# A change to a kernel

A Trainium2 kernel in raw Bass. Each change is traced through the code before it is run; then its result is given, and at the end why.

## The inputs

From the reference program:

~~~python
D_MODEL = 1024
BATCH = 1
SEQ = 1024
DEPTH = 1
ATTN_HEADS = 16
ATTN_KV_HEADS = 4
ATTN_HEAD_DIM = 64
ATTN_GROUPS = ATTN_HEADS // ATTN_KV_HEADS
ATTN_WIDTH = ATTN_HEADS * ATTN_HEAD_DIM
ATTN_KV_WIDTH = ATTN_KV_HEADS * ATTN_HEAD_DIM
WINDOW = 128
ATTN_BLOCK = 128
MLSTM_HEADS = 8
MLSTM_QK_DIM = 64
MLSTM_V_DIM = 128
MLSTM_QK_WIDTH = MLSTM_HEADS * MLSTM_QK_DIM
MLSTM_V_WIDTH = MLSTM_HEADS * MLSTM_V_DIM
MLSTM_CHUNK = 64
CONV_WIDTH = 4
FORGET_BIAS_LO = 3.0
FORGET_BIAS_HI = 6.0
M_INIT = -1e30
RMS_EPS = 1e-6
SPLIT_SIZES = (ATTN_WIDTH, ATTN_KV_WIDTH, ATTN_KV_WIDTH, ATTN_WIDTH,
               MLSTM_QK_WIDTH, MLSTM_QK_WIDTH, MLSTM_V_WIDTH, MLSTM_HEADS, MLSTM_HEADS,
               MLSTM_V_WIDTH, MLSTM_V_WIDTH, D_MODEL, D_MODEL)
SPLIT_IDX = tuple(sum(SPLIT_SIZES[:i + 1]) for i in range(len(SPLIT_SIZES) - 1))
PROJ_WIDTH = sum(SPLIT_SIZES)
F_GATE_OFFSET = sum(SPLIT_SIZES[:8])
kernel_name = 'hybrid_swa_sink_mlstm_gated_merge'
def setup_inputs(seed: int = 0) -> dict:
    key = jax.random.key(seed)
    ks = jax.random.split(key, 12)
    nrm = jax.random.normal
    x = nrm(ks[0], (BATCH, SEQ, D_MODEL), jnp.float32)
    norm_w = 1.0 + 0.02 * nrm(ks[1], (DEPTH, D_MODEL), jnp.float32)
    w_in = nrm(ks[2], (DEPTH, D_MODEL, PROJ_WIDTH), jnp.float32) * (D_MODEL ** -0.5)
    b_in = 0.01 * nrm(ks[3], (DEPTH, PROJ_WIDTH), jnp.float32)
    b_in = b_in.at[:, F_GATE_OFFSET:F_GATE_OFFSET + MLSTM_HEADS].add(
        jnp.linspace(FORGET_BIAS_LO, FORGET_BIAS_HI, MLSTM_HEADS, dtype=jnp.float32))
    attn_sinks = 0.5 * nrm(ks[4], (DEPTH, ATTN_HEADS), jnp.float32)
    conv_w = nrm(ks[5], (DEPTH, CONV_WIDTH, 2 * MLSTM_QK_WIDTH), jnp.float32) * (CONV_WIDTH ** -0.5)
    conv_b = 0.01 * nrm(ks[6], (DEPTH, 2 * MLSTM_QK_WIDTH), jnp.float32)
    mlstm_norm_w = 1.0 + 0.02 * nrm(ks[7], (DEPTH, MLSTM_V_WIDTH), jnp.float32)
    w_branch_attn = nrm(ks[8], (DEPTH, ATTN_WIDTH, D_MODEL), jnp.float32) * (ATTN_WIDTH ** -0.5)
    w_branch_mlstm = nrm(ks[9], (DEPTH, MLSTM_V_WIDTH, D_MODEL), jnp.float32) * (MLSTM_V_WIDTH ** -0.5)
    w_out = nrm(ks[10], (DEPTH, D_MODEL, D_MODEL), jnp.float32) * (D_MODEL ** -0.5)
    final_norm_w = 1.0 + 0.02 * nrm(ks[11], (D_MODEL,), jnp.float32)
    return {'x': x, 'norm_w': norm_w, 'w_in': w_in, 'b_in': b_in, 'attn_sinks': attn_sinks,
            'conv_w': conv_w, 'conv_b': conv_b, 'mlstm_norm_w': mlstm_norm_w,
            'w_branch_attn': w_branch_attn, 'w_branch_mlstm': w_branch_mlstm,
            'w_out': w_out, 'final_norm_w': final_norm_w}
def setup_inputs(seed=0):
    import zlib
    import numpy as np
    out = dict(_drawn_inputs(seed))
    spreads = {}
    factors = {'norm_w': 6.757,
     'attn_sinks': 200.0,
     'conv_b': 64.0,
     'mlstm_norm_w': 110.849,
     'final_norm_w': 22.621}
    for name, (base, spread) in spreads.items():
        noise = np.random.default_rng([zlib.crc32(name.encode()), seed]).standard_normal(out[name].shape)
        drawn = base * np.exp(spread * noise) if base else spread * noise
        out[name] = __import__('jax').numpy.asarray(drawn.astype(out[name].dtype))
    for name, factor in factors.items():
        out[name] = (out[name] * factor).astype(out[name].dtype)
    return out
~~~

## The kernel

This version passes the check below. Parts that the changes do not touch are left out, as marked.

~~~python
import concourse.bass as bass
from concourse import mybir
from contextlib import ExitStack
F32 = mybir.dt.float32
F32R = mybir.dt.float32r
BF16 = mybir.dt.bfloat16
I8 = mybir.dt.int8
ALU = mybir.AluOpType
ACT = mybir.ActivationFunctionType
AXX = mybir.AxisListType.X
ds = bass.ds
P = 128
D = 1024
T = 1024
KT = D // P
NB = T // P
HEADS, KV, HD = 16, 4, 64
GR = HEADS // KV
MH, MK, MV = 8, 64, 128
PAIRS = MH // 2
EPS = 1e-6
NEG = -1e30
BANK = 512
KB = 1024
# ... lines 25 to 27 left out
R_NORM, R_MNORM, R_CONVW, R_CONVB, ROWS = 68, 76, 84, 116, 124
STD_TILES, BA, BM, BO = 5, 5, 13, 21
GATES = 1
TERMS = 3
MMS = 2 * KT * TERMS
KH = KT // 2
PRODUCT = KH * TERMS
PAIR = 7 * PRODUCT
WPAIRS = 32
OPAIRS = NB // 2
# ... lines 38 to 48 left out
def later(i):
# ... lines 50 to 66 left out
def build(nc, x, norm_w, w_in, b_in, sinks, conv_w, conv_b, mnorm_w, wba, wbm, w_out, fnorm_w, out):
    ctx = ExitStack()
    with ctx:
        def sem(name):
            return ctx.enter_context(nc.semaphore(name))
        BASE = 16512
        H_AT = BASE
        W_AT = H_AT + 112 * KB
        EV_AT = W_AT + 34 * KB
        M_AT = EV_AT + 8 * KB
        kept = [M_AT + 43744]
        def at(name, offset, shape, dt=F32):
            return nc.alloc_sbuf_tensor_at(name, shape, dt, offset=offset)
# ... lines 80 to 100 left out
        o11, o_s2, o12, o22, o_s3, o_s1, o_s4 = [h_block(name, n) for n, name in
                                                  enumerate(("o11", "o_s2", "o12", "o22", "o_s3", "o_s1", "o_s4"))]
        def h_full(name, n, part):
            return at(name, H_AT + 16 * KB * n + 8 * KB * part, [P, KH, BANK])
# ... lines 105 to 111 stand in the diff
        w22 = at("w22", W_AT + 6 * KB, [P, KH, P])
        t1 = at("t1", W_AT + 8 * KB, [P, KH, P])
        t2 = at("t2", W_AT + 10 * KB, [P, KH, P])
# ... lines 115 to 119 left out
        ring0, ring1 = ring(0, 26), ring(1, 30)
        w_raw = [at(f"w_raw{s}", W_AT + 4 * KB * s, [P, KT, P]) for s in range(2)]
        w_hi = [at(f"w_hi{s}", W_AT + o * KB, [P, KT, P], F32R) for s, o in enumerate((16, 8, 24))]
# ... lines 123 to 132 stand in the diff
        g_f = at("g_f", M_AT + 4096, [MH, T])
        f12 = at("f12", M_AT + 8224, [P, KH, BANK])
        s4_sum = at("s4_sum", M_AT + 20512, [P, KH, BANK])
# ... lines 136 to 173 left out
        merged = at("merged", M_AT, [P, KT, T])
        o_t2 = at("o_t2", M_AT + 32768, [P, KH, P])
        x_more = at("x_more", M_AT + 35488, [P, 2, T])
# ... lines 177 to 190 left out
        sumsq = sb("sumsq", [P, 2 * NB])
# ... lines 192 to 202 left out
        pair_decay = sb("pair_decay", [P, NB])
        pair_norm = sb("pair_norm", [P, 2])
        den = sb("den", [P, 2])
# ... lines 206 to 211 stand in the diff
        FRESH = 6
        X = [4, 5, 6, 7]
        O_BANKS = [(4, 5, 6, 7), (2, 3, 0, 1)]
# ... lines 215 to 219 left out
        scr_if = nc.dram_tensor("gates_scratch", [2, MH, T], F32).ap()
        scr_end = nc.dram_tensor("ends_scratch", [2, MH * NB, 1], F32).ap()
        scr_before = nc.dram_tensor("before_scratch", [MH, NB], F32).ap()
# ... lines 223 to 229 stand in the diff
        vectors_in = sem("vectors_in")
        x_in = [sem(f"x_in{t}") for t in range(NB)]
        gate_slot_clear = sem("gate_slot_clear")
        w_in_sem = [sem(f"w_landed{s}") for s in range(2)]
        w_split = sem("w_split")
        tile_done = sem("tile_done")
# ... lines 236 to 269 left out
        sum_made = sem("sum_made")
        w1_hi = sem("w1_hi")
        w2_hi = sem("w2_hi")
        w3_hi = sem("w3_hi")
        w4_hi = sem("w4_hi")
        w5_hi = sem("w5_hi")
        w6_hi = sem("w6_hi")
        w7_hi = sem("w7_hi")
        w1_ready = sem("w1_ready")
        w2_ready = sem("w2_ready")
        w3_ready = sem("w3_ready")
        w4_ready = sem("w4_ready")
        w5_ready = sem("w5_ready")
        w6_ready = sem("w6_ready")
        w7_ready = sem("w7_ready")
        p1_done = sem("p1_done")
        p2_done = sem("p2_done")
        p3_done = sem("p3_done")
        p4_done = sem("p4_done")
        p5_done = sem("p5_done")
        p6_done = sem("p6_done")
        p7_done = sem("p7_done")
        a_copied = sem("a_copied")
        b_out = sem("b_out")
        c_out = sem("c_out")
        c11_out = sem("c11_out")
        c12_out = sem("c12_out")
        c21_out = sem("c21_out")
        c22_out = sem("c22_out")
# ... lines 299 to 352 left out
        wo_sum = sem("wo_sum")
        wo_stored = sem("wo_stored")
        um_free = sem("um_free")
        wo_again = [sem(f"wo_again{n}") for n in range(3)]
        wo_hi_ready = sem("wo_hi_ready")
        wo_split = sem("wo_split")
        merged_ready = sem("merged_ready")
        merged_rest = sem("merged_rest")
        res_sumsq = sem("res_sumsq")
        res_var = sem("res_var")
        res_root = sem("res_root")
        y_ready = sem("y_ready")
        y_out = [sem(f"y_out{s}") for s in range(2)]
        passed = sem("passed")
        sp_passed = sem("sp_passed")
# ... lines 368 to 375 stand in the diff
            return q_T[:, j, token_half(h)]
        def z_dest(j, h):
# ... lines 378 to 383 stand in the diff
            return mz[:, j, token_half(h)]
        def ua_part(k):
# ... lines 386 to 397 left out
        block = ctx.enter_context(nc.Block())
# ... lines 399 to 401 left out
        x_rows = x.rearrange("(t p) d -> p t d", p=P)
        wo_rows = w_out.rearrange("(k p) n -> p k n", p=P)
        out_rows = out.rearrange("(t p) d -> p t d", p=P)
        @block.sync
        def _(sp):
            for t in range(4):
                sp.dma_start(xs[:, t, :], x_rows[:, t, :]).then_inc(x_in[t], 16)
            for row, src in ((R_Q, b_in[0:MI0]), (R_O, b_in[MO0:GM0 + D]), (R_NORM, norm_w),
                             (R_MNORM, mnorm_w), (R_CONVB, conv_b)):
                rows = src.shape[0] // P
# ... lines 412 to 520 left out
            sp.wait_ge(p3_done, WPAIRS)
            u_block(2, scr_m, UM_f[:, 2, 1], um_in)
            def weights(t0, tiles):
                cols = [c if isinstance(c, int) else sp.snap(c) for _, _, c in tiles]
                need = [n if isinstance(n, int) else sp.snap(n) for n in (t0 + j - 1 for j, _, _ in tiles)]
                for (j, src, _), c, n in zip(tiles, cols, need):
                    sp.wait_ge(w_split, n)
                    sp.sem_inc(sp_passed, 1)
                    s = slot(BA + j)
                    sp.dma_start(w_raw[s][:], src[:, :, ds(c, P)]).then_inc(w_in_sem[s], 16)
# ... lines 531 to 533 left out
            def output_weights():
                sp.wait_ge(tile_done, BM)
# ... lines 536 to 574 stand in the diff
            sp.wait_ge(v_out, 16 * 2)
            sp.wait_ge(ga_out, 16 * KV)
            sp.wait_ge(gm_out, 16 * PAIRS)
        @block.gpsimd
        def _(pool):
# ... lines 580 to 664 left out
            for j in range(2):
                s = slot(BA + j)
                pool.wait_ge(first_w_hi, j + 1)
                if j == 0:
                    pool.wait_ge(p2_done, WPAIRS)
                if j == 1:
                    pool.wait_ge(ua_ready, KT)
                nc.gpsimd.tensor_tensor(flat(w_lo[s][:]), flat(w_raw[s][:]), flat(w_hi[s][:]).bitcast(F32), ALU.subtract)\
                    .then_inc(w_split, 1)
            def split_tiles(i):
                for j in range(2):
                    s, t = slot(BA + j), BA + 2 * i + j
                    pool.wait_ge(w_in_sem[s], landed(BA + j) + 16 * i)
                    pool.wait_ge(tile_done, t - 1)
                    split(flat(w_raw[s][:]), flat(w_hi[s][:]), flat(w_lo[s][:]))
            with pool.Fori(1, KT) as i:
# ... lines 681 to 717 stand in the diff
            def dense(t, s, lo, hi, gate=None, halves=False):
                for m in range(lo, hi):
# ... lines 720 to 730 left out
                if hi == MMS:
                    mm.then_inc(tile_done, 1)
# ... lines 733 to 786 left out
            def turn_attention_v(n):
                pe.wait_ge(tile_out, 4 + n)
                for c in range(NB):
                    mm = nc.tensor.transpose(ps[:, X[2 * n + c // 4], (c % 4) * P:(c % 4 + 1) * P],
                                             ev[:, n, c * P:(c + 1) * P], ident[:])
# ... lines 792 to 799 stand in the diff
                    mm = nc.tensor.matmul(ps[:, bank, :], w[:, k, :], h[:, k, :], start=(m == 0), stop=(m == PRODUCT - 1))
                return mm
            def product_1(i, lo, hi):
                if lo == 0:
                    pe.wait_ge(w1_ready, i + 1)
                    until(pe, c21_out, i)
                mm = terms(BANK_A, ring0, h11, lo, hi)
                if hi == PRODUCT:
                    mm.then_inc(p1_done, 1)
            def product_6(i, lo, hi):
                if lo == 0:
                    pe.wait_ge(w6_ready, i + 1)
# ... lines 812 to 1005 left out
            def branch_a_step(i):
                if not later(i):
                    pe.wait_ge(c22_out, WPAIRS)
                branch(BA + 2 * i, 1, ua_part, None if later(i) else ua_landed)
                if not later(i):
                    pe.wait_ge(c12_out, WPAIRS)
# ... lines 1012 to 1015 left out
                branch(BM + 1 + 2 * i, 0, um_part, None, final(i, KT // 2))
            ended(pe, KT // 2, branch_m_step)
# ... lines 1018 to 1062 stand in the diff
        @block.scalar
        def _(act):
            A = nc.scalar.activation
            def squares_of(t):
                act.wait_ge(x_in[t], 16)
                act.drain()
                A(ev[:, 0, :], xs[:, t, :], ACT.Square, accum_out=sumsq[:, t:t + 1]).then_inc(x_sumsq, 1)
# ... lines 1070 to 1072 left out
            def high_parts(half):
                for k in range(KT):
                    act.wait_ge(x_turned, KT * half + k + 1)
                    A(H[half][k // KH][0][:, k % KH, :], ps[:, BANKS[half][k], :], ACT.Copy,
                      scale=par[:, R_NORM + k:R_NORM + k + 1]).then_inc(hT_hi_ready, 1)
# ... lines 1078 to 1303 left out
            def mlstm_step(p):
# ... lines 1305 to 1409 left out
                def sum_squares(c):
                    act.drain()
                    act.wait_ge(m_den, 8 * p + c + 1)
                    for j in range(2):
                        if j:
                            act.drain()
                        ins = A(junk[:], v1[:, c, j, 0:MV], ACT.Square, scale=den_inv[:, c, j:j + 1],
                                accum_out=sumsq[:, 2 * c + j:2 * c + j + 1])
                    return ins
                for c in range(NB):
# ... lines 1420 to 1426 left out
                    if c:
                        act.wait_ge(m_state, 8 * p + c)
                        for j in range(2):
                            ins = A(inter[:, j, :], ps[:, X[3], j * (MV + 1):(j + 1) * (MV + 1)], ACT.Copy,
                                    scale=tok_gate[:, c, 1, j:j + 1])
# ... lines 1432 to 1460 left out
            def gate_tanh_of(j, n):
                act.wait_ge(gate_in[j], 16 * n)
                A(ev[:, j, :], ev[:, j, :], ACT.Tanh, scale=0.5).then_inc(gate_tanh, 1)
            act.wait_ge(gm_out, 16 * PAIRS)
            def branch_a_step(i):
# ... lines 1466 to 1472 left out
                if not final(i, KT // 2):
                    for j in range(2):
                        A(UM[:, ds(i, 1), 0, j, :], UM_f[:, ds(i, 1), 1, j, :], ACT.Copy).then_inc(um_hi, 1)
                else:
                    act.wait_ge(mu_ready, PAIRS)
# ... lines 1478 to 1488 stand in the diff
                    act.wait_ge(tile_out, BM - 1 + n)
                else:
                    act.wait_ge(merged_ready, n - 1)
# ... lines 1492 to 1588 stand in the diff
            def variance(t):
                dve.wait_ge(x_sumsq, t + 1)
                V.tensor_scalar(rstd[:, t:t + 1], sumsq[:, t:t + 1], 1.0 / D, EPS, ALU.mult, ALU.add).then_inc(x_var, 1)
# ... lines 1592 to 1594 left out
            def normalised(t):
                inverse_root(t)
                dve.drain()
                V.tensor_scalar(xs[:, t, :], xs[:, t, :], rstd[:, t:t + 1], None, ALU.mult).then_inc(x_norm, 1)
            def low_parts(half):
                for k in range(KT):
                    hi, lo = H[half][k // KH]
                    dve.wait_ge(hT_hi_ready, KT * half + k + 1)
# ... lines 1603 to 1984 left out
            def branch_a_step(i):
                for j in range(2):
# ... lines 1987 to 1993 left out
                    V.tensor_tensor(lo, full, hi.bitcast(F32), ALU.subtract).then_inc(um_ready, 1)
                    dve.wait_ge(gate_tanh, n + 1)
                    dve.wait_ge(tile_done, BA + 1 + n)
# ... lines 1997 to 2005 stand in the diff
                if n == 2:
                    dve.wait_ge(wo_in, 16 * 4)
                    V.tensor_tensor(f_s1[:], f_o21[:], f_o22[:], ALU.add).then_inc(wo_sum, 1)
# ... lines 2009 to 2024 stand in the diff
                    ins = V.scalar_tensor_tensor(ev[:, j, part], ev[:, j, part], 1.0, dense_ps(BM + j)[:, part],
                                                 ALU.add, ALU.mult)
# ... lines 2027 to 2030 left out
                if last:
                    gated(slice(0, 2 * P)).then_inc(merged_ready, 1)
                else:
# ... lines 2034 to 2058 stand in the diff
                V.tensor_tensor(r, sumsq[:, 2 * j:2 * j + 1], sumsq[:, 2 * j + 1:2 * j + 2], ALU.add)
                dve.drain()
                V.tensor_scalar(r, r, 1.0 / D, EPS, ALU.mult, ALU.add).then_inc(res_var, 1)
# ... lines 2062 to 2122 stand in the diff
    import concourse.bacc as bacc
    from concourse.bass_utils import run_bass_kernel_spmd
    ins = {"x": x[0], "norm_w": norm_w[0], "w_in": w_in[0], "b_in": b_in[0], "attn_sinks": attn_sinks[0],
# ... lines 2126 to 2138 left out
~~~

## The check

Each version is built for the chip and then run in the instruction-level simulator with its race detector on. The run must end, and the outputs must be finite and agree with the reference within bounds. A version can fail by a data race, a semaphore race, a deadlock, NaN or inf, wrong values, a read of memory that it has not written, or a refusal by the build. The simulator fills memory that was never written with NaN and refuses most reads of bytes that still belong to an earlier tile. The race detector takes semaphore waits and drains, with what follows from them, as order. Queue order serves between TensorE's matmuls and transposes, except in the row-tile case below; on another engine it does not order a compute instruction's write after an earlier compute instruction's read, whatever the distance. It also counts as data races, when nothing orders them, two engines on one PSUM bank and 32-partition quadrant, reads included; two matmuls from different row tiles of one tiling mode into one bank and quadrant; and two Pool instructions in which different Q7 cores both read or both write the same 16 partitions, the cores being counted from each operand's start partition. A wait on an engine's compute instruction covers its earlier compute instructions. Most reads of SBUF or PSUM bytes last written under another tensor's name are refused, padding included.

## Change 1, to the kernel above

~~~diff
--- before.py
+++ after.py
@@ -105,7 +105,9 @@
         f_o11, f_o12, f_o22 = h_full("f_o11", 0, 1), h_full("f_o12", 2, 1), h_full("f_o22", 3, 1)
         f_o21, f_s1, f_s3 = h_full("f_o21", 1, 1), h_full("f_s1", 1, 0), h_full("f_s3", 1, 1)
         f_s2, f_s4 = h_full("f_s2", 1, 1), h_full("f_s4", 1, 0)
-        f_again = [h_full(f"f_again{n}", n, 1) for n in (4, 5, 6)]
+        s3_hi = at("s3_hi", H_AT + 32 * KB, [P, KH, BANK], F32R)
+        s3_lo = at("s3_lo", H_AT + 24 * KB, [P, KH, BANK], F32R)
+        f_again = [h_full(f"f_again{n}", n, 1) for n in (5, 6)]
         w11 = at("w11", W_AT, [P, KH, P])
         w21 = at("w21", W_AT + 2 * KB, [P, KH, P])
         w12 = at("w12", W_AT + 4 * KB, [P, KH, P])
@@ -123,10 +125,12 @@
         w_lo = [at(f"w_lo{s}", W_AT + (o + 4) * KB, [P, KT, P], F32R) for s, o in enumerate((16, 8, 24))]
         um_hi67 = at("um_hi67", W_AT + 26 * KB, [P, 2, T], F32R)
         o_ring = [(at(f"o_ring{n}_hi", W_AT + o * KB, [P, KH, P], F32R),
-                   at(f"o_ring{n}_lo", W_AT + (o + 2) * KB, [P, KH, P], F32R)) for n, o in enumerate((8, 12, 16, 20, 26))]
+                   at(f"o_ring{n}_lo", W_AT + (o + 2) * KB, [P, KH, P], F32R)) for n, o in enumerate((8, 12, 4, 26, 30))]
         o_t1 = at("o_t1", W_AT + 24 * KB, [P, KH, P])
-        o_t3 = at("o_t3", W_AT + 30 * KB, [P, KH, P])
-        o_t4 = at("o_t4", W_AT + 32 * KB, [P, KH, P])
+        o_t3 = at("o_t3", W_AT, [P, KH, P])
+        o_t4 = at("o_t4", W_AT + 2 * KB, [P, KH, P])
+        fnw = at("fnw", W_AT + 16 * KB, [P, T])
+        squares = at("squares", W_AT + 20 * KB, [P, BANK])
         ev = at("ev", EV_AT, [P, 2, T])
         xs = at("xs", M_AT, [P, NB, T])
         g_i = at("g_i", M_AT, [MH, T])
@@ -206,6 +210,7 @@
         den_inv = sb("den_inv", [P, NB, 2])
         gate_T = sb("gate_T", [P, 4, MH, NB])
         c_in_order = at("c_in_order", kept[0], [P, T])
+        x_early = at("x_early", kept[0], [P, T])
         c_split = sb("c_split", [P, T], F32R)
         ps = ctx.enter_context(nc.psum_tensor("ps", [P, 8, BANK], F32))
         BANKS = [[0, 2, 4, 5, 6, 7, 1, 3], [4, 5, 1, 3, 6, 7, 4, 5]]
@@ -223,7 +228,8 @@
         scr_decay = nc.dram_tensor("decay_scratch", [MH * NB, 1], F32).ap()
         scr_u = nc.dram_tensor("u_scratch", [KT, P, T], F32).ap()
         scr_m = nc.dram_tensor("m_scratch", [KT, P, T], F32).ap()
-        scr_s = nc.dram_tensor("s_scratch", [3, P, KH, BANK], F32).ap()
+        scr_s = nc.dram_tensor("s_scratch", [2, P, KH, BANK], F32).ap()
+        scr_split = nc.dram_tensor("s_split_scratch", [2, P, KH, BANK], F32).ap()
         scr_a = nc.dram_tensor("ga_scratch", [KT, P, T], F32).ap()
         scr_g = nc.dram_tensor("gm_scratch", [KT, P, T], F32).ap()
         params_in = sem("params_in")
@@ -368,8 +374,6 @@
         def merged_part(half, o, j):
             n = 2 * o + j
             return merged[:, KH * half:KH * half + KH, n * P:(n + 1) * P]
-        fnw = w_raw[0][:].rearrange("p k n -> p (k n)")
-        squares = w_raw[1][:].rearrange("p k n -> p (k n)")
         def token_half(h):
             return slice(h * BANK, (h + 1) * BANK)
         def q_part(j, h):
@@ -378,6 +382,19 @@
             return silu_z[:, j, token_half(h)]
         def ev_part(j, h):
             return ev[:, j, token_half(h)]
+        def y_part(o, j, h, half=True):
+            part = slice(2 * h, 2 * h + 2) if half else slice(0, 4)
+            if o == 0:
+                return ev[:, j, :].rearrange("p (a n) -> p a n", a=4)[:, part, :]
+            return merged[:, 4 * j + part.start:4 * j + part.stop, 2 * P * (o - 1):2 * P * o]
+        def x_part(o, j, h):
+            rows = x_more[:, j, :] if o else x_early[:] if j else ev[:, 0, :]
+            return rows.rearrange("p (a n) -> p a n", a=4)[:, 2 * h:2 * h + 2, :]
+        def out_part(t, h, half):
+            rows = out_rows[:, t, :].rearrange("p (a n) -> p a n", a=4)
+            return rows[:, 2 * h:2 * h + 2, :] if half else rows
+        def o_bank(bank):
+            return ps[:, bank, :].rearrange("p (a n) -> p a n", a=2)
         def raw_part(j, h):
             return raw[:, j, 3 + h * BANK:3 + (h + 1) * BANK]
         def mz_dest(j, h):
@@ -536,39 +553,46 @@
                 for half, dst in ((0, f_o11), (0, f_o21), (1, f_o22), (1, f_o12)):
                     first = BANK if dst in (f_o21, f_o22) else 0
                     sp.dma_start(dst[:], wo_rows[:, KH * half:KH * half + KH, first:first + BANK]).then_inc(wo_in, 16)
-            def keep_sum(n, made, f):
-                sp.wait_ge(wo_sum, made)
-                sp.dma_start(scr_s[n], f[:]).then_inc(wo_stored, 16)
             for i in range(KT // 2):
                 weights(BM + 2 * i, [(0, wbm_cols, 2 * P * i), (1, wbm_cols, P + 2 * P * i)])
                 if i == 0:
                     output_weights()
-                if i == 1:
-                    keep_sum(1, 1, f_s1)
-                    keep_sum(0, 2, f_s3)
                 if i == 2:
-                    keep_sum(2, 4, f_s4)
-            sp.wait_ge(w_split, BO)
-            sp.dma_start(fnw, fnorm_w.partition_broadcast(P)).then_inc(vectors_in, 16)
-            sp.wait_ge(wo_stored, 16 * 3)
-            for n in range(3):
-                sp.wait_ge(um_free, n + 1)
-                sp.dma_start(f_again[n][:], scr_s[n]).then_inc(wo_again[n], 16)
+                    sp.wait_ge(wo_sum, 1)
+                    sp.dma_start(scr_s[0], f_s1[:]).then_inc(wo_stored, 16)
+                    sp.wait_ge(wo_hi_ready, 1)
+                    sp.dma_start(scr_split[0], s3_hi[:].bitcast(F32)).then_inc(wo_stored, 16)
+                    sp.wait_ge(wo_sum, 3)
+                    sp.dma_start(scr_split[1], s3_lo[:].bitcast(F32)).then_inc(wo_stored, 16)
+            sp.wait_ge(wo_sum, 5)
+            sp.dma_start(scr_s[1], f_s4[:]).then_inc(wo_stored, 16)
+            sp.dma_start(x_early[:], x_rows[:, 1, :]).then_inc(x_in[1], 16)
+            sp.wait_ge(merged_ready, KT - 1)
+            sp.dma_start(ev[:, 0, :], x_rows[:, 0, :]).then_inc(x_in[0], 16)
+            sp.wait_ge(wo_stored, 16 * 4)
+            sp.wait_ge(um_free, 1)
+            for part in range(2):
+                sp.dma_start(o_s3[part][:].bitcast(F32), scr_split[part]).then_inc(wo_again[0], 16)
+            for n in range(2):
+                sp.wait_ge(um_free, n + 2)
+                sp.dma_start(f_again[n][:], scr_s[n]).then_inc(wo_again[n + 1], 16)
             sp.wait_ge(tile_done, BO)
             for j in range(2):
-                sp.dma_start(x_more[:, j, :], x_rows[:, j, :]).then_inc(x_in[j], 16)
+                sp.dma_start(x_more[:, j, :], x_rows[:, 2 + j, :]).then_inc(x_in[2 + j], 16)
+            sp.dma_start(fnw[:], fnorm_w.partition_broadcast(P)).then_inc(vectors_in, 16)
             for o in range(OPAIRS):
                 last = o == OPAIRS - 1
+                if o and not last:
+                    for j in range(2):
+                        sp.wait_ge((c21_out, c22_out)[j], WPAIRS + o + 1)
+                        sp.dma_start(x_more[:, j, :], x_rows[:, 2 * o + j + 2, :]).then_inc(x_in[2 * o + j + 2], 16)
                 for j in range(2):
-                    if not last:
-                        sp.wait_ge((c21_out, c12_out)[j], WPAIRS + o + 1)
-                        sp.dma_start(x_more[:, j, :], x_rows[:, 2 * o + j + 2, :]).then_inc(x_in[j], 16)
                     sp.wait_ge(y_ready, 2 * o + j + 1)
-                    part = slice(0, BANK) if last and j == 1 else slice(0, D)
-                    sp.dma_start(out_rows[:, 2 * o + j, part], ev[:, j, part]).then_inc(y_out[j], 16)
+                    half = last and j == 1
+                    sp.dma_start(out_part(2 * o + j, 0, half), y_part(o, j, 0, half)).then_inc(y_out[j], 16)
                 if last:
                     sp.wait_ge(y_ready, NB + 1)
-                    sp.dma_start(out_rows[:, NB - 1, BANK:D], ev[:, 1, BANK:D]).then_inc(y_out[1], 16)
+                    sp.dma_start(out_part(NB - 1, 1, True), y_part(o, 1, 1, True)).then_inc(y_out[1], 16)
             for s in range(2):
                 sp.wait_ge(y_out[s], 16 * (NB // 2 + s))
                 sp.wait_ge(k_out[s], 16)
@@ -681,37 +705,42 @@
                 split_tiles(i)
             def sub(dst, a, b):
                 return nc.gpsimd.tensor_tensor(dst, a, b, ALU.subtract)
-            for o in range(OPAIRS):
+            def o_sum(dst, half_a, a, half_b, b, o, part):
+                right = merged_part(half_b, o, b) if half_b is not None else b
+                return sub(dst[:, part, :], merged_part(half_a, o, a)[:, part, :], right[:, part, :])
+            every, early, late = slice(0, KH), slice(0, KH - 1), slice(KH - 1, KH)
+            pool.wait_ge(merged_ready, KH)
+            o_sum(o_t1, 0, 1, 0, 0, 0, every).then_inc(sum_made, 1)
+            pool.wait_ge(w1_hi, WPAIRS + 1)
+            sub(o_ring[0][1][:], merged_part(0, 0, 0), o_ring[0][0][:].bitcast(F32)).then_inc(w1_ready, 1)
+            pool.wait_ge(merged_ready, KT - 1)
+            pool.drain()
+            o_sum(o_t2, 1, 1, None, o_t1, 0, early)
+            o_sum(o_t3, 1, 1, 0, 1, 0, early)
+            pool.drain()
+            o_sum(o_t4, 1, 0, None, o_t2, 0, early)
+            pool.wait_ge(merged_ready, KT)
+            o_sum(o_t2, 1, 1, None, o_t1, 0, late).then_inc(sum_made, 1)
+            o_sum(o_t3, 1, 1, 0, 1, 0, late).then_inc(sum_made, 1)
+            pool.drain()
+            o_sum(o_t4, 1, 0, None, o_t2, 0, late).then_inc(sum_made, 1)
+            pool.wait_ge(w6_hi, WPAIRS + 1)
+            sub(o_ring[1][1][:], o_t2[:], o_ring[1][0][:].bitcast(F32)).then_inc(w6_ready, 1)
+            pool.wait_ge(merged_rest, 1)
+            for o in range(1, OPAIRS):
                 i = WPAIRS + o
-                w11_o, w12_o = merged_part(0, o, 0), merged_part(0, o, 1)
-                w21_o, w22_o = merged_part(1, o, 0), merged_part(1, o, 1)
-                pool.wait_ge(merged_ready, KH)
-                if o:
-                    pool.wait_ge(merged_rest, 1)
-                    pool.wait_ge(w5_ready, i)
-                sub(o_t1[:], w12_o, w11_o).then_inc(sum_made, 1)
-                if o:
-                    pool.drain()
-                    sub(o_t2[:], w22_o, o_t1[:]).then_inc(sum_made, 1)
-                pool.wait_ge(w1_hi, i + 1)
-                sub(o_ring[0][1][:], w11_o, o_ring[0][0][:].bitcast(F32)).then_inc(w1_ready, 1)
-                if o == 0:
-                    pool.wait_ge(merged_ready, KT)
-                    pool.drain()
-                    sub(o_t2[:], w22_o, o_t1[:]).then_inc(sum_made, 1)
+                pool.wait_ge(w7_ready, i)
+                o_sum(o_t3, 1, 1, 0, 1, o, every).then_inc(sum_made, 1)
+                pool.wait_ge(w5_ready, i)
+                o_sum(o_t1, 0, 1, 0, 0, o, every).then_inc(sum_made, 1)
+                pool.drain()
+                pool.wait_ge(w6_ready, i)
+                o_sum(o_t2, 1, 1, None, o_t1, o, every).then_inc(sum_made, 1)
+                pool.drain()
+                pool.wait_ge(w4_ready, i)
+                o_sum(o_t4, 1, 0, None, o_t2, o, every).then_inc(sum_made, 1)
                 pool.wait_ge(w6_hi, i + 1)
                 sub(o_ring[1][1][:], o_t2[:], o_ring[1][0][:].bitcast(F32)).then_inc(w6_ready, 1)
-                if o:
-                    pool.wait_ge(w7_ready, i)
-                else:
-                    pool.wait_ge(tile_done, BO)
-                sub(o_t3[:], w22_o, w12_o).then_inc(sum_made, 1)
-                if o:
-                    pool.wait_ge(w4_ready, i)
-                sub(o_t4[:], w21_o, o_t2[:]).then_inc(sum_made, 1)
-                if o == 0:
-                    pool.wait_ge(w3_hi, i + 1)
-                    sub(o_ring[4][1][:], w22_o, o_ring[4][0][:].bitcast(F32)).then_inc(w3_ready, 1)
         @block.tensor
         def _(pe):
             W_SLOT = (0, 1, 2, 1, 0)
@@ -792,8 +821,10 @@
                 mm.then_inc(v_turned, 1)
             pe.wait_ge(s1_made, 1)
             turn_attention_v(0)
-            def terms(bank, weights, tokens, lo, hi):
+            def terms(bank, weights, tokens, lo, hi, late=None):
                 for m in range(lo, hi):
+                    if late is not None and m == PRODUCT - TERMS:
+                        late()
                     k, term = divmod(m, TERMS)
                     w = weights[(0, 0, 1)[term]]
                     h = tokens[(0, 1, 0)[term]]
@@ -1018,45 +1049,40 @@
             def output_pair(o):
                 i = WPAIRS + o
                 bank_a, bank_b, bank_c, bank_d = O_BANKS[o % 2]
-                def output_2():
-                    pe.wait_ge(w2_ready, i + 1)
-                    if o >= 2:
-                        pe.wait_ge(c12_out, i - 1)
-                    terms(bank_c, o_ring[2], o12, 0, PRODUCT).then_inc(p2_done, 1)
+                def w2_rest():
+                    pe.wait_ge(w2_ready, i + 2)
                 pe.wait_ge(w1_ready, i + 1)
                 if o == 0:
                     pe.wait_ge(wo_split, 4)
                 if o == 1:
                     pe.wait_ge(tile_out, BO)
                 if o >= 2:
-                    pe.wait_ge(c21_out, i - 1)
+                    pe.wait_ge(c12_out, i - 1)
                 terms(bank_a, o_ring[0], o11, 0, PRODUCT).then_inc(p1_done, 1)
                 if o == 0:
-                    output_2()
+                    pe.wait_ge(w2_ready, i + 1)
+                    terms(bank_c, o_ring[2], o12, 0, PRODUCT, late=w2_rest).then_inc(p2_done, 1)
                 pe.wait_ge(w6_ready, i + 1)
-                if o >= 2:
-                    pe.wait_ge(c22_out, i - 1)
                 terms(bank_b, o_ring[1], o_s2, 0, PRODUCT).then_inc(p6_done, 1)
                 if o:
-                    output_2()
-                pe.wait_ge(w7_ready, i + 1)
-                if o >= 2:
-                    pe.wait_ge(c_out, i - 1)
-                if o == 0:
-                    pe.wait_ge(wo_split, 5)
-                terms(bank_d, o_ring[3], o_s3, 0, PRODUCT).then_inc(p7_done, 1)
+                    pe.wait_ge(w2_ready, i + 2)
+                    terms(bank_c, o_ring[2], o12, 0, PRODUCT).then_inc(p2_done, 1)
                 pe.wait_ge(w4_ready, i + 1)
                 pe.wait_ge(a_copied, i + 1)
                 terms(bank_a, o_ring[0], o22, 0, PRODUCT).then_inc(p4_done, 1)
+                pe.wait_ge(w7_ready, i + 1)
+                if o == 0:
+                    pe.wait_ge(wo_again[0], 16 * 2)
+                terms(bank_d, o_ring[3], o_s3, 0, PRODUCT).then_inc(p7_done, 1)
                 pe.wait_ge(w5_ready, i + 1)
                 pe.wait_ge(b_out, i + 1)
                 if o == 0:
-                    pe.wait_ge(wo_split, 6)
+                    pe.wait_ge(wo_split, 5)
                 terms(bank_b, o_ring[1], o_s1, 0, PRODUCT).then_inc(p5_done, 1)
                 pe.wait_ge(w3_ready, i + 1)
                 pe.wait_ge(c11_out, i + 1)
                 if o == 0:
-                    pe.wait_ge(wo_split, 7)
+                    pe.wait_ge(wo_split, 6)
                 terms(bank_c, o_ring[4], o_s4, 0, PRODUCT).then_inc(p3_done, 1)
             for o in range(OPAIRS):
                 output_pair(o)
@@ -1478,11 +1504,8 @@
                     for j in range(2):
                         A(um_hi67[:, j, :], mz[:, j, :], ACT.Copy).then_inc(um_hi, 1)
             ended(act, KT // 2, branch_a_step)
-            def output_high(n, made, block, f):
-                act.wait_ge(wo_sum, made)
-                if n == 3:
-                    act.wait_ge(wo_stored, 16 * 3)
-                A(block[0][:], f[:], ACT.Copy).then_inc(wo_hi_ready, 1)
+            def output_high(hi, f):
+                A(hi[:], f[:], ACT.Copy).then_inc(wo_hi_ready, 1)
             for n in range(KT):
                 i, j = divmod(n, 2)
                 if n < 2:
@@ -1492,97 +1515,115 @@
                 gate_row(j, scr_g, n)
                 if n >= 1:
                     gate_tanh_of((n - 1) % 2, KT // 2 + (n - 1) // 2 + 1)
-                if n == 5:
-                    output_high(0, 3, o11, f_o11)
-                    output_high(1, 4, o12, f_o12)
+                if n == 3:
+                    act.wait_ge(wo_sum, 2)
+                    output_high(s3_hi, f_s3)
+                if n == 4:
+                    output_high(o11[0], f_o11)
+                    output_high(o22[0], f_o22)
                 if n == 6:
-                    output_high(2, 4, o22, f_o22)
-                    output_high(3, 4, o_s2, f_s2)
+                    act.wait_ge(wo_stored, 16 * 3)
+                    output_high(o12[0], f_o12)
             gate_tanh_of(1, KT)
+            act.wait_ge(wo_stored, 16 * 4)
+            output_high(o_s2[0], f_s2)
             def o_high(n, src):
                 return A(o_ring[n][0][:], src, ACT.Copy)
+            def sums_made(o, first_pair, later):
+                act.wait_ge(sum_made, 4 * (WPAIRS + o) + (later if o else first_pair))
             def o_high_1(o):
                 if o == 0:
+                    act.wait_ge(merged_ready, KH)
                     act.wait_ge(tile_done, BO - 1)
                 else:
+                    act.wait_ge(merged_rest, 1)
                     act.wait_ge(p4_done, WPAIRS + o)
                 o_high(0, merged_part(0, o, 0)).then_inc(w1_hi, 1)
-            def o_high_6(o):
-                act.wait_ge(sum_made, 4 * (WPAIRS + o) + 2)
-                if o:
-                    act.wait_ge(p5_done, WPAIRS + o)
-                o_high(1, o_t2[:]).then_inc(w6_hi, 1)
             def o_high_2(o):
-                if o:
-                    act.wait_ge(p2_done, WPAIRS + o)
-                else:
-                    act.wait_ge(merged_ready, KT)
-                    act.wait_ge(tile_done, BO)
+                act.wait_ge(merged_rest, 1)
+                act.wait_ge(p2_done, WPAIRS + o)
                 o_high(2, merged_part(1, o, 0)).then_inc(w2_hi, 1)
-            def o_high_7(o):
-                act.wait_ge(sum_made, 4 * (WPAIRS + o) + 3)
-                if o:
-                    act.wait_ge(p7_done, WPAIRS + o)
-                o_high(3, o_t3[:]).then_inc(w7_hi, 1)
+            def first_high_2(part):
+                A(o_ring[2][0][:, part, :], merged_part(1, 0, 0)[:, part, :], ACT.Copy).then_inc(w2_hi, 1)
             def o_high_3(o):
                 if o:
                     act.wait_ge(p3_done, WPAIRS + o)
                 o_high(4, merged_part(1, o, 1)).then_inc(w3_hi, 1)
             def o_high_4(o):
-                act.wait_ge(sum_made, 4 * (WPAIRS + o) + 4)
+                sums_made(o, 4, 4)
                 act.wait_ge(p1_done, WPAIRS + o + 1)
                 o_high(0, o_t4[:]).then_inc(w4_hi, 1)
             def o_high_5(o):
+                sums_made(o, 1, 2)
                 act.wait_ge(p6_done, WPAIRS + o + 1)
                 o_high(1, o_t1[:]).then_inc(w5_hi, 1)
+            def o_high_6(o):
+                sums_made(o, 2, 3)
+                if o:
+                    act.wait_ge(p5_done, WPAIRS + o)
+                o_high(1, o_t2[:]).then_inc(w6_hi, 1)
+            def o_high_7(o):
+                sums_made(o, 3, 1)
+                if o:
+                    act.wait_ge(p7_done, WPAIRS + o)
+                else:
+                    act.wait_ge(tile_done, BO)
+                o_high(3, o_t3[:]).then_inc(w7_hi, 1)
             def again_high(n, block):
-                act.wait_ge(wo_again[n], 16)
+                act.wait_ge(wo_again[n + 1], 16)
                 A(block[0][:], f_again[n][:], ACT.Copy).then_inc(wo_hi_ready, 1)
-            def square(o, n, j, half):
-                part = token_half(half)
-                act.wait_ge((c11_out, c21_out, c22_out, c12_out)[n], WPAIRS + o + 1)
-                A(squares[:, part], ev[:, j, part], ACT.Square, accum_out=sumsq[:, 2 * j + half:2 * j + half + 1])\
-                    .then_inc(res_sumsq, 1)
+            def square(o, done, j, half):
+                act.wait_ge(done, WPAIRS + o + 1)
+                n = 2 * j + half
+                A(squares[:].rearrange("p (a n) -> p a n", a=2), y_part(o, j, half), ACT.Square,
+                  accum_out=sumsq[:, n:n + 1]).then_inc(res_sumsq, 1)
             def res_root_of(o, j):
                 act.wait_ge(res_var, 2 * o + j + 1)
                 A(rstd[:, j:j + 1], rstd[:, j:j + 1], ACT.Sqrt).then_inc(res_root, 1)
-            act.wait_ge(merged_ready, KH)
             o_high_1(0)
-            o_high_2(0)
+            act.wait_ge(merged_ready, KT - 1)
+            act.wait_ge(w_split, BO - 1)
+            first_high_2(slice(0, KH - 1))
+            act.wait_ge(merged_ready, KT)
+            first_high_2(slice(KH - 1, KH))
             o_high_6(0)
             for o in range(OPAIRS):
                 last = o == OPAIRS - 1
                 act.wait_ge(p1_done, WPAIRS + o + 1)
+                if o == 0:
+                    act.wait_ge(merged_rest, 1)
+                A(y_part(o, 1, 0), o_bank(O_BANKS[o % 2][0]), ACT.Copy, scale=0.5).then_inc(a_copied, 1)
+                o_high_4(o)
                 if o:
-                    act.wait_ge(y_out[0], 16 * o)
-                A(ev[:, 0, 0:BANK], ps[:, O_BANKS[o % 2][0], :], ACT.Copy, scale=0.5).then_inc(a_copied, 1)
-                if o == 0:
-                    again_high(0, o_s3)
+                    res_root_of(o - 1, 1)
+                else:
                     o_high_7(0)
-                    again_high(1, o_s1)
-                o_high_4(o)
+                    o_high_3(0)
+                    again_high(0, o_s1)
                 o_high_5(o)
                 if o == 0:
-                    o_high_3(0)
-                    again_high(2, o_s4)
+                    again_high(1, o_s4)
+                    o_high_1(1)
                 if not last:
-                    act.wait_ge(merged_rest, 1)
                     o_high_2(o + 1)
-                square(o, 0, 0, 0)
+                if o:
+                    act.wait_ge(res_sumsq, 4 * o)
+                square(o, c11_out, 0, 0)
+                if o and not last:
+                    o_high_1(o + 1)
                 if not last:
-                    o_high_1(o + 1)
-                square(o, 1, 0, 1)
+                    o_high_7(o + 1)
+                act.wait_ge(res_sumsq, 4 * o + 1)
+                square(o, c21_out, 0, 1)
+                res_root_of(o, 0)
                 if not last:
                     o_high_6(o + 1)
-                act.wait_ge(res_sumsq, 4 * o + 2)
-                square(o, 2, 1, 1)
-                res_root_of(o, 0)
-                if not last:
-                    o_high_7(o + 1)
-                square(o, 3, 1, 0)
-                res_root_of(o, 1)
+                square(o, c22_out, 1, 1)
                 if not last:
                     o_high_3(o + 1)
+                act.wait_ge(res_sumsq, 4 * o + 3)
+                square(o, c12_out, 1, 0)
+            res_root_of(OPAIRS - 1, 1)
         @block.vector
         def _(dve):
             V = nc.vector
@@ -1997,9 +2038,12 @@
                     V.scalar_tensor_tensor(merged[:, ds(n, 1), :].rearrange("p a n -> p (a n)"), ev[:, j, :], 1.0,
                                            dense_ps(BA + j), ALU.add, ALU.mult).then_inc(tile_out, 1)
             ended(dve, KT // 2, branch_a_step)
-            def output_low(n, block, f):
+            def output_low(n, lo, hi, f):
                 dve.wait_ge(wo_hi_ready, n)
-                V.tensor_tensor(block[1][:], f[:], block[0][:].bitcast(F32), ALU.subtract).then_inc(wo_split, 1)
+                return V.tensor_tensor(lo[:], f[:], hi[:].bitcast(F32), ALU.subtract)
+            def first_low_2(part):
+                V.tensor_tensor(o_ring[2][1][:, part, :], merged_part(1, 0, 0)[:, part, :],
+                                o_ring[2][0][:, part, :].bitcast(F32), ALU.subtract).then_inc(w2_ready, 1)
             for n in range(KT):
                 i, j = divmod(n, 2)
                 last = n == KT - 1
@@ -2009,16 +2053,20 @@
                     dve.drain()
                     V.tensor_tensor(f_s3[:], f_o11[:], f_o21[:], ALU.subtract).then_inc(wo_sum, 1)
                 if n == 4:
-                    dve.wait_ge(wo_stored, 16 * 2)
+                    output_low(1, s3_lo, s3_hi, f_s3).then_inc(wo_sum, 1)
+                if n == 5:
+                    dve.wait_ge(wo_stored, 16 * 3)
                     V.tensor_tensor(f_s2[:], f_s1[:], f_o11[:], ALU.subtract).then_inc(wo_sum, 1)
                     dve.drain()
                     V.tensor_tensor(f_s4[:], f_o12[:], f_s2[:], ALU.subtract).then_inc(wo_sum, 1)
                 if n == 6:
-                    output_low(1, o11, f_o11)
-                    output_low(2, o12, f_o12)
-                if n == 7:
-                    output_low(3, o22, f_o22)
-                    output_low(4, o_s2, f_s2)
+                    output_low(2, o11[1], o11[0], f_o11).then_inc(wo_split, 1)
+                    output_low(3, o22[1], o22[0], f_o22).then_inc(wo_split, 1)
+                if last:
+                    output_low(4, o12[1], o12[0], f_o12).then_inc(wo_split, 1)
+                    output_low(5, o_s2[1], o_s2[0], f_s2).then_inc(wo_split, 1)
+                    dve.wait_ge(w2_hi, WPAIRS + 1)
+                    first_low_2(slice(0, KH - 1))
                 dve.wait_ge(gate_tanh, KT + n + 1)
                 dve.wait_ge(tile_done, BM + 1 + n)
                 def gated(part):
@@ -2034,25 +2082,26 @@
                     gated(slice(0, T)).then_inc(merged_ready, 1)
             def o_low(n, src):
                 return V.tensor_tensor(o_ring[n][1][:], src, o_ring[n][0][:].bitcast(F32), ALU.subtract)
+            def o_low_1(o):
+                dve.wait_ge(w1_hi, WPAIRS + o + 1)
+                o_low(0, merged_part(0, o, 0)).then_inc(w1_ready, 1)
             def o_low_2(o):
-                dve.wait_ge(w2_hi, WPAIRS + o + 1)
+                dve.wait_ge(w2_hi, WPAIRS + o + 2)
                 o_low(2, merged_part(1, o, 0)).then_inc(w2_ready, 1)
-            def o_low_7(o):
-                dve.wait_ge(w7_hi, WPAIRS + o + 1)
-                o_low(3, o_t3[:]).then_inc(w7_ready, 1)
+            def o_low_3(o):
+                dve.wait_ge(w3_hi, WPAIRS + o + 1)
+                o_low(4, merged_part(1, o, 1)).then_inc(w3_ready, 1)
             def o_low_4(o):
                 dve.wait_ge(w4_hi, WPAIRS + o + 1)
                 o_low(0, o_t4[:]).then_inc(w4_ready, 1)
             def o_low_5(o):
                 dve.wait_ge(w5_hi, WPAIRS + o + 1)
                 o_low(1, o_t1[:]).then_inc(w5_ready, 1)
-            def o_low_3(o):
-                dve.wait_ge(w3_hi, WPAIRS + o + 1)
-                o_low(4, merged_part(1, o, 1)).then_inc(w3_ready, 1)
+            def o_low_7(o):
+                dve.wait_ge(w7_hi, WPAIRS + o + 1)
+                o_low(3, o_t3[:]).then_inc(w7_ready, 1)
             def half_of(bank, dst, src):
-                return V.scalar_tensor_tensor(dst, ps[:, bank, :], 0.5, src, ALU.mult, ALU.add)
-            def x_part(j, h):
-                return x_more[:, j, token_half(h)]
+                return V.scalar_tensor_tensor(dst, o_bank(bank), 0.5, src, ALU.mult, ALU.add)
             def scaled(o, j):
                 r = rstd[:, j:j + 1]
                 dve.wait_ge(res_sumsq, 4 * o + 2 * j + 2)
@@ -2062,61 +2111,70 @@
                 dve.wait_ge(res_root, 2 * o + j + 1)
                 V.reciprocal(r, r)
                 dve.drain()
-                for part in (slice(0, BANK), slice(BANK, D)) if o == OPAIRS - 1 and j == 1 else (slice(0, D),):
-                    V.scalar_tensor_tensor(ev[:, j, part], ev[:, j, part], r, fnw[:, part], ALU.mult, ALU.mult)\
-                        .then_inc(y_ready, 1)
-            dve.wait_ge(vectors_in, 16 * 4)
-            o_low_2(0)
+                halves = o == OPAIRS - 1 and j == 1
+                for h in range(2 if halves else 1):
+                    y = y_part(o, j, h, halves)
+                    w = fnw[:].rearrange("p (a n) -> p a n", a=4)
+                    w = w[:, 2 * h:2 * h + 2, :] if halves else w
+                    V.scalar_tensor_tensor(y, y, r, w, ALU.mult, ALU.mult).then_inc(y_ready, 1)
+            dve.wait_ge(w2_hi, WPAIRS + 2)
+            first_low_2(slice(KH - 1, KH))
             gated(slice(2 * P, T)).then_inc(merged_rest, 1)
-            output_low(5, o_s3, f_again[0])
-            o_low_7(0)
             dve.drain()
             for o in range(OPAIRS):
                 i = WPAIRS + o
                 bank_a, bank_b, bank_c, bank_d = O_BANKS[o % 2]
                 last = o == OPAIRS - 1
-                if o:
-                    o_low_4(o)
+                c11, c21, c12, c22 = y_part(o, 0, 0), y_part(o, 0, 1), y_part(o, 1, 0), y_part(o, 1, 1)
+                dve.wait_ge(x_in[2 * o], 16 * 2)
+                dve.wait_ge(p1_done, i + 1)
+                half_of(bank_a, c11, x_part(o, 0, 0))
+                o_low_4(o)
+                if o == 0:
+                    o_low_7(0)
+                    o_low_3(0)
+                else:
+                    scaled(o - 1, 1)
                 dve.wait_ge(a_copied, i + 1)
                 dve.wait_ge(p6_done, i + 1)
-                if o:
-                    dve.wait_ge(y_out[1], 16 * o)
-                half_of(bank_b, ev_part(1, 0), ev_part(0, 0)).then_inc(b_out, 1)
+                half_of(bank_b, c12, c12).then_inc(b_out, 1)
                 if o == 0:
-                    o_low_4(0)
-                    output_low(6, o_s1, f_again[1])
+                    output_low(6, o_s1[1], o_s1[0], f_again[0]).then_inc(wo_split, 1)
                 o_low_5(o)
-                dve.wait_ge(x_in[0], 16 * (o + 2))
-                V.tensor_tensor(ev_part(0, 0), ev_part(0, 0), x_part(0, 0), ALU.add)
-                dve.drain()
                 dve.wait_ge(p2_done, i + 1)
-                half_of(bank_c, ev_part(0, 0), ev_part(0, 0)).then_inc(c11_out, 1)
+                half_of(bank_c, c11, c11).then_inc(c11_out, 1)
                 if o == 0:
-                    output_low(7, o_s4, f_again[2])
-                dve.wait_ge(p7_done, i + 1)
-                half_of(bank_d, ev_part(1, 1), ev_part(1, 0)).then_inc(c_out, 1)
-                dve.drain()
-                V.tensor_tensor(x_part(0, 1), x_part(0, 1), ev_part(1, 1), ALU.add)
-                dve.wait_ge(x_in[1], 16 * (o + 2))
-                V.tensor_tensor(ev_part(1, 1), ev_part(1, 1), x_part(1, 1), ALU.add)
-                dve.drain()
-                dve.wait_ge(p4_done, i + 1)
-                half_of(bank_a, ev_part(0, 1), x_part(0, 1)).then_inc(c21_out, 1)
-                dve.wait_ge(p5_done, i + 1)
-                half_of(bank_b, ev_part(1, 0), ev_part(1, 0))
-                half_of(bank_b, ev_part(1, 1), ev_part(1, 1)).then_inc(c22_out, 1)
-                dve.drain()
-                V.tensor_tensor(ev_part(1, 0), ev_part(1, 0), x_part(1, 0), ALU.add)
+                    output_low(7, o_s4[1], o_s4[0], f_again[1]).then_inc(wo_split, 1)
+                    o_low_1(1)
                 if not last:
                     o_low_2(o + 1)
+                dve.wait_ge(p4_done, i + 1)
+                half_of(bank_a, c21, x_part(o, 0, 1))
+                if o and not last:
+                    o_low_1(o + 1)
+                dve.drain()
+                dve.wait_ge(p7_done, i + 1)
+                half_of(bank_d, c22, c12)
+                dve.drain()
+                V.tensor_tensor(c21, c21, c22, ALU.add).then_inc(c21_out, 1)
+                dve.drain()
+                dve.wait_ge(x_in[2 * o + 1], 16 * 2)
+                V.tensor_tensor(c22, c22, x_part(o, 1, 1), ALU.add)
+                V.tensor_tensor(c12, c12, x_part(o, 1, 0), ALU.add)
+                if not last:
+                    o_low_7(o + 1)
+                dve.drain()
+                dve.wait_ge(p5_done, i + 1)
+                half_of(bank_b, c22, c22).then_inc(c22_out, 1)
+                half_of(bank_b, c12, c12)
+                if o == 0:
+                    dve.wait_ge(vectors_in, 16 * 4)
                 scaled(o, 0)
                 dve.wait_ge(p3_done, i + 1)
-                half_of(bank_c, ev_part(1, 0), ev_part(1, 0)).then_inc(c12_out, 1)
-                if not last:
-                    o_low_7(o + 1)
-                scaled(o, 1)
+                half_of(bank_c, c12, c12).then_inc(c12_out, 1)
                 if not last:
                     o_low_3(o + 1)
+            scaled(OPAIRS - 1, 1)
 def kernel(x, norm_w, w_in, b_in, attn_sinks, conv_w, conv_b, mlstm_norm_w, w_branch_attn, w_branch_mlstm,
            w_out, final_norm_w):
     import numpy as np
~~~

### Trace

1. Hunks in order.
 - Buffers: `s3_hi` and `s3_lo` are new and `f_again` drops to two. `o_ring` offsets move to 8, 12, 4, 26, 30 KB, `o_t3`/`o_t4` to 0 and 2 KB, and `fnw`/`squares` get their own names at 16 and 20 KB. `x_early` is placed on `kept[0]`.
 - DRAM: `scr_s` has 2 slots and `scr_split` is new.
 - Helpers: `y_part`, `x_part`, `out_part`, `o_bank`.
 - SP: new order of stores (`wo_stored`), reloads (`wo_again`, `um_free`) and x rows (`x_in`).
 - Pool: new order of the sums (`sum_made`), first pair split by k.
 - PE: `terms` gets `late`; output products are ordered 1, 6, 2, 4, 7, 5, 3; the bank guard becomes `c12_out`.
 - ACT: new `output_high`, `first_high_2`, `square`, and a new loop order.
 - DVE: `s3_lo` is made in place, `c11` is read from bank A before `a_copied`, and the remaining sums are reordered.

2. SBUF places for the saved sums. `f_s3 = h_full(.., 1, 1)` is at H+16+8 = 24 KB, and `s3_lo` is also at 24 KB. Is the in-place subtraction safe? `V.tensor_tensor(lo[:], f[:], hi[:].bitcast(F32), ...)` writes each element at the address it reads, with the same shape. ACT's read of `f_s3` ends before `wo_hi_ready` 1, which `output_low(1, ...)` waits for. `s3_hi` at 32 KB shares bytes with the high half of block 2, `o12[0]`. ACT writes `o12[0]` at n=6 after `wait_ge(wo_stored, 48)`. The fourth store needs `wo_sum` 5, which DVE raises only after its own wait for `wo_stored` 48, so 48 means all three landed.

3. `wo_sum` counts: f_s1 = 1, f_s3 = 2, s3_lo = 3, f_s2 = 4, f_s4 = 5. SP waits 1, then `wo_hi_ready` 1, then 3, then 5. `f_s2` overwrites `s3_lo`, and `f_s4` overwrites `f_s1`, both after `wo_stored` 48. The counts agree.

4. Can the gate phase deadlock? SP at i=2 blocks until `wo_sum` 3, made by DVE at the head of n=4. DVE n=3 needs `tile_done` BM+4, whose weights were issued at i=1, and `gate_tanh` for n=3, which ACT gives inside its n=4. ACT n=4 needs `merged_ready` 3, from DVE n=2. There is no cycle. DVE at n=7 waits `wo_hi_ready` 5: ACT needs `wo_stored` 64, and SP needs `wo_sum` 5 from DVE n=5, so this is satisfiable. DVE at n=7 also waits `w2_hi` 33. ACT's `first_high_2` needs `merged_ready` 7 (DVE n=6), `tile_done` 20 and `w_split` 20, all independent of DVE n=7.

5. x rows. Does `dve.wait_ge(x_in[2 * o], 32)` count right? Row t's first load gives 16; the printed loop covers t=0..3, and the first loads of 4..7 are in left-out lines. The reloads are: rows 0 and 1 early, 2 and 3 after `tile_done` BO, 4 and 5 at o=1, 6 and 7 at o=2. Each gets one more 16. `x_more[:, 0]` is reloaded at o=1 after `c21_out` 34, which follows both reads of row 2. `x_more[:, 1]` follows `c22_out` 34, after both additions of row 3. `ev[:, 0]` is reloaded after `merged_ready` 7, when DVE has finished gate row 6. `x_early` takes 4096 bytes from M+43744, and `x_more` ends at M+43680, so there is no overlap between them.

6. PE bank reuse. O_BANKS alternate: o=0 has (4,5,6,7), o=1 has (2,3,0,1), o=2 has (4,5,6,7) again. At o=2, i=34, the guard is `c12_out` 33, the last PSUM read of pair 0 on DVE. ACT's read of bank 4 at o=0 precedes `a_copied` 33, on which DVE waited earlier. The guard therefore covers both readers.

7. Bank A within a pair. PE overwrites it with product 4 after
 `pe.wait_ge(w4_ready, i + 1)` and `pe.wait_ge(a_copied, i + 1)`.
 The DVE read `half_of(bank_a, c11, x_part(o, 0, 0))` comes before `o_low_4(o)` on DVE, and a wait on a compute instruction covers the engine's earlier compute instructions, so PE is ordered behind both readers.

8. Are the two readers of bank A ordered against each other? ACT runs
 `act.wait_ge(p1_done, WPAIRS + o + 1)`, then at o=0 `act.wait_ge(merged_rest, 1)`, then `A(y_part(o, 1, 0), o_bank(O_BANKS[o % 2][0]), ACT.Copy, scale=0.5).then_inc(a_copied, 1)`.
 DVE runs
 `dve.wait_ge(x_in[2 * o], 16 * 2)`, `dve.wait_ge(p1_done, i + 1)`, `half_of(bank_a, c11, x_part(o, 0, 0))`.
 The wait `dve.wait_ge(a_copied, i + 1)` stands only after `half_of`, `o_low_4` and `o_low_7`/`o_low_3` or `scaled`. For o=0 both engines wait for `p1_done` 33 and both read bank 4 on all 128 partitions. `merged_rest` is raised by DVE before this read, so it does not put ACT behind it. `x_in[0]` comes from SP's DMA after `merged_ready`, and says nothing of ACT's copy.

9. Could an indirect chain order them? For DVE first, ACT would have to wait on something that DVE raises after `half_of`; the next DVE increment is `w4_ready`, which ACT does not wait on. For ACT first, DVE would have to wait on something ACT raises at or after the copy; `w4_hi` and `a_copied` both come after `half_of` in DVE's order. At o=1 the same holds on bank 2: the last DVE increment before the read is `w3_ready`, and both sides are released by `p1_done` 34. At o=3 it is bank 2 again with `p1_done` 36. The removed code had DVE wait `a_copied` before any of its PSUM reads in the pair, and took c11 from the copied SBUF half, so this second reader is new.

10. Does a read against a read matter? The Trainium skill (PSUM — Partial Sum Buffer) states that ScalarE and VectorE on the same bank and quadrant at once raise `PSUM_COLLISION`, reads against reads included, and that the colliding readers mostly get wrong data. The check's detector counts the same pair. The destinations differ (`ev[:, 0]` half against `ev[:, 1]` half), but the bank is the same, so this is a finding.

11. Remaining places, briefly.
 - Bank B: only DVE reads it, and product 5 waits `b_out`. Bank C: `c11_out` guards product 3. Bank D is read once by DVE, and pair o+2 is guarded by `c12_out`.
 - Operands: each `scalar_tensor_tensor` has at most one PSUM tensor input, and Pool touches only SBUF.
 - `y_part` for o=1 writes `merged` columns 0:256, whose pair 0 readers finished before `p3_done` 33, which DVE awaited.
 - ACT's ring-0 high write at o=1 follows `p4_done` 33.
 - Sum counts for o≥1: t3 = 1, t1 = 2, t2 = 3, t4 = 4, matching `sums_made`.
 - `first_high_2` writes `o_ring[2]` at W+4 KB, over `w_raw[1]`, after `w_split` 20. The slot mapping is in left-out lines.

12. Weighing. No build refusal or deadlock shows in the printed lines. The unordered ScalarE and VectorE reads of bank A arise in every pair, starting with bank 4 at o=0, on any schedule, because no semaphore lies between them. The forecast is a data race in the form of a PSUM bank conflict, met once the first output product completes.

Verdict before the run: it fails with a data race (chance of passing: 7 in 100).

### Result

The version failed with a data race.

~~~text
PsumBankConflict: PSUM bank conflict (core 0): DVE READ(ps) and the earlier Activation READ(ps) both use PSUM bank 4, partitions 0-31, and nothing orders them: the earlier instruction is Activation instruction #903 and engine DVE is only synchronized with Activation instructions through #901.
Prior Instruction I-7551 : ACT Activation wait:S[merged_rest]>=1 out=[dt.float32@ev_137_set+1024:[[2048, 128], [1, 512]]] in=[dt.float32@ps_set+2048:[[4096, 128], [1, 512]], 0, 0.5, 0] func=ActivationFunctionType.Copy  update:S[a_copied]++1
Current Instruction I-9820 : DVE TensorScalarPtr wait:S[p1_done]>=33 out=[dt.float32@ev_137_set:[[2048, 128], [1, 512]]] in=[dt.float32@ps_set+2048:[[4096, 128], [1, 512]], 0.5, dt.float32@ev_137_set:[[2048, 128], [1, 512]]] op0=AluOpType.mult reverse0=False op1=AluOpType.add reverse1=False apply_transpose=False is_tensor_scalar_addr=False is_scalar_tensor_tensor=True is_tensor_tensor_scan=False negate_second_output=False 
~~~

## Trying a fix

Steps 8 and 9: Activation #903 (I-7551) and DVE I-9820 both read bank 4, DVE synchronized only through #901. Moving `a_copied` above c11's first read supplies the order. At o=0, c11's second in-place update also lost the drain separating it from the first; it is restored.

~~~diff
--- before.py
+++ after.py
@@ -2129,4 +2129,5 @@
                 dve.wait_ge(x_in[2 * o], 16 * 2)
                 dve.wait_ge(p1_done, i + 1)
+                dve.wait_ge(a_copied, i + 1)
                 half_of(bank_a, c11, x_part(o, 0, 0))
                 o_low_4(o)
@@ -2136,5 +2137,4 @@
                 else:
                     scaled(o - 1, 1)
-                dve.wait_ge(a_copied, i + 1)
                 dve.wait_ge(p6_done, i + 1)
                 half_of(bank_b, c12, c12).then_inc(b_out, 1)
@@ -2142,4 +2142,5 @@
                     output_low(6, o_s1[1], o_s1[0], f_again[0]).then_inc(wo_split, 1)
                 o_low_5(o)
+                dve.drain()
                 dve.wait_ge(p2_done, i + 1)
                 half_of(bank_c, c11, c11).then_inc(c11_out, 1)
~~~

The DVE read of bank A now follows the ScalarE copy in every pair. No cycle arises: before that copy ScalarE needs only `p1_done`, `merged_rest` and results of the previous pair, all produced before the new wait. No count changes and no space is taken. What remains is a later fault in the reordered pair loop or in left-out lines that this conflict hid; the printed counts and reuse guards agree, so passing is likely. Chance of passing: 80 in 100.

The patched version passed the check.

The run confirms that the conflict on bank A is gone; the patched version was not run on a chip. The patch cures the fault and gives up letting `c11` start ahead of ScalarE's copy. The drain, untested alone, adds nothing for `c11` in later pairs, where `scaled(o - 1, 1)` already drains between its two updates. The forecast's "only" is false: `o_high_6(0)`, before the first copy, also needs this pair's `sum_made`.

## Why change 1 failed

The check and the Trainium skill's PSUM page give the rule: two engines on one bank and quadrant must be ordered, reads included. Before the change, DVE's wait for the copy stood ahead of its PSUM reads in the pair; the change put the read of bank A for `c11` above that wait.

A chip could be harmed too, if the two reads overlap in time: the page measured `PSUM_COLLISION` and mostly wrong data for colliding ScalarE and VectorE reads.

The trace in hindsight. The forecast before the change was run was right, and steps 8 and 9 decided it. One line of step 1 is false for the first pair: there PE issues the products in the order 1, 2, 6, 4, 7, 5, 3, and only later pairs run 1, 6, 2, 4, 7, 5, 3; the verdict does not rest on it. The recounts hold: `wo_sum` reaches 5, `wo_stored` 48 after three stores, `x_more` ends at M+43680, and pair o=3 uses bank 2 with `p1_done` 36. Step 11 passed over the rewrite of `c11` in the first pair, before which the patched version puts a drain; no run shows whether the check would have refused it without. Steps 2, 5 and 11 lean partly on left-out lines: the block layout, the first loads of rows 4 to 7 and the slot mapping. Step 5 also takes M+43744, the first value of `kept[0]`, as the start of `x_early`; several `sb` calls stand before it, and if `sb`, whose body is left out, advances `kept[0]`, `x_early` starts higher, which still leaves it clear of `x_more`. The failing run settles the bank conflict only.

To carry over. When a change makes a second engine read a PSUM bank directly instead of the copied half, check that a wait, direct or through other engines, puts one of the two readers behind the other; that both wait for the matmul does not order them. Then check that a drain, or a semaphore wait that covers the write, stands before the new result's next reader on the same engine.
